# A change to a kernel

A Trainium2 kernel in raw Bass. Each change is traced through the code before it is run; then its result is given, and at the end why.

## The inputs

From the reference program:

~~~python
D_MODEL = 1024
BATCH = 1
SEQ = 512
DEPTH = 2
N_A = DEPTH // 2
N_B = DEPTH - N_A
POOL_WINDOWS = (2, 4, 8, 16)
POOL_GROUP = D_MODEL // len(POOL_WINDOWS)
N_HEADS = 16
HEAD_DIM = 64
N_KV_GROUPS = 4
HEADS_PER_GROUP = N_HEADS // N_KV_GROUPS
CMP_STRIDE = 16
CMP_LEN = 2 * CMP_STRIDE
CMP_HIDDEN = 128
SLC_BLOCK = 64
N_SELECT = 16
WINDOW = 512
Q_BLOCK = 64
N_BRANCH = 3
ROPE_THETA = 500000.0
ROT_DIM = HEAD_DIM // 4
D_FF = 2816
CONV_W = 3
PLE_DIM = 256
EPS = 1e-6
NEG = -1e30
FORCE_SCORE = 1e4
N_Q_HEADS = 8
N_KV_HEADS = 2
GROUP = N_Q_HEADS // N_KV_HEADS
WINDOW_2 = 128
ATTN_BLOCK = WINDOW_2
Q_WIDTH = N_Q_HEADS * HEAD_DIM
KV_WIDTH = N_KV_HEADS * HEAD_DIM
NUM_BUCKETS = 32
MAX_DISTANCE = 128
CONV_CHANNELS = D_MODEL // 2
CONV_WIDTH = 31
EVEN_IN = Q_WIDTH + 2 * KV_WIDTH + 2 * CONV_CHANNELS
EVEN_CAT = Q_WIDTH + CONV_CHANNELS
LRU_WIDTH = D_MODEL
LRU_HEADS = 8
LRU_BLOCK = LRU_WIDTH // LRU_HEADS
LRU_CONV_WIDTH = 4
RG_LRU_C = 8.0
RMS_EPS = 1e-6
LN_EPS = 1e-5
def setup_inputs(seed=0):
    out = dict(first_inputs(seed))
    for name, value in second_inputs(seed + 1).items():
        if name != "x":
            out[name + "_2"] = value
    return out
def setup_inputs(seed=0):
    import zlib
    import numpy as np
    out = dict(_drawn_inputs(seed))
    spreads = {}
    factors = {'norm_kv': 4.431,
     'cmp_pos_k': 8.0,
     'ffn_conv_b': 2.669,
     'norm_ple': 5.079,
     'norm_ffn1_2': 4.685,
     'norm_mix_2': 3.375,
     'norm_ffn2_2': 5.568,
     'attn_sinks_2': 27.675,
     'conv_ln_g_2': 22.066,
     'conv_ln_b_2': 22.727,
     'gate_a_b_2': 47.764,
     'gate_x_b_2': 31.503,
     'norm_final_2': 22.041,
     'conv_b_b_2': 8.0,
     'lru_conv_b_2': 4.387,
     'rel_bias_2': 3.17}
    for name, (base, spread) in spreads.items():
        noise = np.random.default_rng([zlib.crc32(name.encode()), seed]).standard_normal(out[name].shape)
        drawn = base * np.exp(spread * noise) if base else spread * noise
        out[name] = jnp.asarray(drawn.astype(out[name].dtype))
    for name, factor in factors.items():
        out[name] = (out[name] * factor).astype(out[name].dtype)
    return out
~~~

## The kernel

This version passes the check below. Parts that the changes do not touch are left out, as marked.

~~~python
from contextlib import ExitStack
import concourse.bass as bass
import numpy as np
from concourse import mybir
F32 = mybir.dt.float32
F32R = mybir.dt.float32r
BF16 = mybir.dt.bfloat16
I32 = mybir.dt.int32
ALU = mybir.AluOpType
ACT = mybir.ActivationFunctionType
AX = mybir.AxisListType.X
P = 128
T = 512
NT = T // P
D = 1024
ND = D // P
DFF = 2816
NF = DFF // P
HALF_F = NF // 2
SLOT = 16
# ... lines 21 to 23 left out
HD = 64
QK_SCALE = HD ** -0.5
POOL_WINDOWS = (2, 4, 8, 16)
NH = 16
NG = 4
CS = 16
NCMP = T // CS - 1
NC = 32
TAPS = 31
PAD = 3
CC = 4
# ... lines 35 to 64 left out
J0, TILES, SEGS_BEFORE = {}, [], [0]
for _name, _jobs, _tiles, _segs in STAGES:
    J0[_name] = len(TILES)
# ... lines 68 to 73 left out
PREPS = ["up0", "ple0", "kv", "up1", "ple1", "final1", "up2", "mixe", "up3", "up4", "mixo", "up5", "final2"]
GAIN = {"up0": "ffn0", "ple0": "ple0", "kv": "kv", "up1": "ffn1", "ple1": "ple1", "up2": "ffn2", "mixe": "mixe",
        "up3": "ffn3", "up4": "ffn4", "mixo": "mixo", "up5": "ffn5"}
PREP_OF = {n: i for i, n in enumerate(PREPS)}
H_COUNT = {}
_at = 0
for _name in PREPS:
    H_COUNT[_name] = _at
# ... lines 82 to 85 left out
FREE0, _at = {}, 4
for _name, _, _, _ in STAGES:
    FREE0[_name] = _at
    _at += ACC_READS[_name.rstrip("0123456789")]
STAGE_ORDER = []
# ... lines 91 to 100 left out
BAND = P + CS
# ... lines 102 to 108 left out
CS_SHIFTED, CS_DONE = NT + 1 + 2, 2 * NT + 1 + 5 + 1
T_ORDER = (0, 2, 3, 1)
# ... lines 111 to 122 stand in the diff
def use_at(x, kb):
    return sum(NT - k for k in USES[x] if k < kb) * P
# ... lines 125 to 139 left out
def build(nc, a, stop_after=None):
    with ExitStack() as ctx:
        def sb(name, shape, dt=F32, to=ctx):
            return to.enter_context(nc.sbuf_tensor(name, shape, dt))
        def sem(name):
            return ctx.enter_context(nc.semaphore(name))
# ... lines 146 to 153 left out
        h_hi = sb("h_hi", [P, ND, T], F32R)
        h_lo = sb("h_lo", [P, ND, T], F32R)
        w_raw = [sb(f"w_raw{s}", [P, SLOT * P]) for s in range(2)]
        w_hi = [sb(f"w_hi{s}", [P, SLOT * P], F32R) for s in range(2)]
        w_lo = [sb(f"w_lo{s}", [P, SLOT * P], F32R) for s in range(2)]
        vec = sb("vec", [P, NVEC])
        rs = sb("rs", [P, T])
# ... lines 161 to 164 left out
        sq = sb("sq", [P, T])
        silu_g = sb("silu_g", [P, T])
        hid = sb("hid", [P, 2, T])
        ones = sb("ones", [P, P])
        ident = sb("ident", [P, P])
# ... lines 170 to 194 left out
                cw1 = sb("cw1", [P, 2, CS, P], to=sub)
                kvc = sb("kvc", [P, 2, NG * T + 2 * CS], to=sub)
# ... lines 197 to 208 left out
            gates = sb("gates", [P, NT, 48], to=part)
            rs_col = sb("rs_col", [P, NT], to=part)
            cmask = sb("cmask", [P, NT, NC], BF16, to=part)
            cw2 = sb("cw2", [P, 3, HD], to=part)
            cpos_b = sb("cpos_b", [P, 2], to=part)
            rot = sb("rot", [P, P], to=part)
            mask_bf = sb("mask_bf", [P, 2, P], BF16, to=part)
# ... lines 216 to 229 left out
        with ExitStack() as part:
# ... lines 231 to 241 left out
            vz = sb("vz", [P, 2, NT, P], to=part)
            e_rs = sb("e_rs", [P, NT], to=part)
            glu = sb("glu", [P, CC, TAPS - 1 + T], to=part)
            cy = sb("cy", [P, CC, T], to=part)
# ... lines 246 to 250 left out
            sinks = sb("sinks", [P, 8], to=part)
            nsinks = sb("nsinks", [P, 8], to=part)
# ... lines 253 to 261 left out
        bank = [ctx.enter_context(nc.psum_tensor(f"bank{i}", [P, T], F32)) for i in range(8)]
        STAT, CONV_A, CONV_G, MISC, LN = 4, 5, 6, 7, 7
# ... lines 264 to 267 left out
        w_hi_done, w_lo_done = sem("w_hi_done"), sem("w_lo_done")
# ... lines 269 to 271 left out
        acc_free = sem("acc_free")
        x_ready = sem("x_ready")
        h_hi_done, h_lo_done = sem("h_hi_done"), sem("h_lo_done")
        sq_done, sq_added = sem("sq_done"), sem("sq_added")
# ... lines 276 to 284 left out
        pool_u_done, pool_hi_done, pool_lo_done = sem("pool_u_done"), sem("pool_hi_done"), sem("pool_lo_done")
# ... lines 286 to 292 stand in the diff
        gates_done = sem("gates_done")
# ... lines 294 to 306 left out
        kept_a, pv_done = sem("kept_a"), sem("pv_done")
# ... lines 308 to 317 stand in the diff
        lam_vec, lam_act, lgate_done, g_sig = (sem(n) for n in ("lam_vec", "lam_act", "lgate_done", "g_sig"))
# ... lines 319 to 321 left out
        gel_done, y_done, y_hi, y_lo, e_norm, glu_zero = (sem(n) for n in ("gel_done", "y_done", "y_hi", "y_lo", "e_norm", "glu_zero"))
        out_ready, stored = sem("out_ready"), sem("stored")
        fold_set, sq_sum_two = sem("fold_set"), hid[:, 1]
# ... lines 325 to 330 left out
        def col(name, m):
            at = VC[name] + m
            return vec[:, at:at + 1] if isinstance(at, int) else vec[:, bass.ds(at, 1)]
        enabled = STAGE_ORDER if stop_after is None else STAGE_ORDER[:STAGE_ORDER.index(stop_after) + 1]
# ... lines 335 to 339 left out
        def _(sp):
# ... lines 341 to 345 left out
            def load(stage, q, u):
                j = J0[stage] + u
                n = TILES[j] * P
                if j >= 1:
                    sp.wait_ge(w_lo_done, J0[stage] + q - 1)
                sp.dma_start(w_raw[j % 2][:, 0:n], a["w_" + stage][q]).then_inc(w_loaded[j % 2], 16)
            def swap_halves(r):
                sp.wait_ge(acc_free, ROPE_FREE[r])
                for base in (0, HD):
# ... lines 355 to 360 stand in the diff
                n = JOBS_OF[stage]
# ... lines 362 to 367 stand in the diff
                            sp.dma_start(pos_i[:], a["positions"].broadcast_to([P, T])).then_inc(pos_loaded, 16)
                else:
                    pairs(sp, n // 2, lambda i: [load(stage, 2 * i + u, u) for u in range(2)])
            for stage in enabled:
                if stage == "pool":
                    for half in range(2):
                        chunks = slice(half * ND // 2, (half + 1) * ND // 2)
                        sp.dma_start(x[:, chunks], a["x"][:, chunks]).then_inc(x_loaded[half], 16)
                    sp.dma_start(ident[:], a["consts"][:, 0:P]).then_inc(ident_set, 16)
                elif stage in J0:
                    load_all(stage)
                if stage in ("down0", "down1"):
# ... lines 380 to 396 stand in the diff
                    sp.dma_start(relb[:], a["rel_bias"]).then_inc(e_loaded, 16)
                    sp.dma_start(onehot[:], a["onehot"]).then_inc(e_loaded, 16)
                    sp.dma_start(outside[:], a["outside"]).then_inc(e_loaded, 16)
                    sp.dma_start(flip[:], a["consts"][:, 2 * P:3 * P]).then_inc(e_loaded, 16)
                if stage == "einv":
                    sp.wait_ge(diag_vec, 1)
                    sp.dma_start(scratch.ap().rearrange("(h d) -> h d", h=8), diag[:]).then_inc(diag_out, 16)
                    sp.wait_ge(diag_out, 16)
# ... lines 405 to 416 left out
        def _(pe):
            def three(out, wh, wl, mh, ml, first, final):
                pe.matmul(out, wh, mh, start=first, stop=False)
                pe.matmul(out, wh, ml, start=False, stop=False)
                return pe.matmul(out, wl, mh, start=False, stop=final)
            def tile_of(slot, n):
                return w_hi[slot][:, n * P:(n + 1) * P], w_lo[slot][:, n * P:(n + 1) * P]
# ... lines 424 to 451 left out
            def up(n):
                stage = f"up{n}"
                def body(i):
                    for u in range(2):
                        f, slot = 2 * i + u, (J0[stage] + u) % 2
                        pe.wait_ge(w_lo_done, J0[stage] + f + 1)
                        for g in range(2):
                            pe.wait_ge(acc_free, FREE0[stage] + 2 * f + g - 3)
                            for k in range(ND):
                                if u == 0 and g == 0:
                                    pe.wait_ge(h_lo_done, H_COUNT[stage] + k + 1)
# ... lines 463 to 466 left out
                                (stats_of_both if n == 2 else stats)(stage)
# ... lines 468 to 474 stand in the diff
                        pe.wait_ge(w_lo_done, J0[stage] + 4 * i + u + 1)
# ... lines 476 to 484 left out
            def ple(l):
                stage = f"ple{l}"
                pe.wait_ge(x_ready, x_before(stage) + ND - 1)
                def body(i):
                    for u in range(2):
# ... lines 490 to 492 left out
                        for k in range(ND):
                            if u == 0:
                                pe.wait_ge(h_lo_done, H_COUNT[stage] + k + 1)
# ... lines 496 to 499 left out
                        pe.wait_ge(acc_free, FREE0[stage] + 2 * m - 2)
                        pe.wait_ge(p_lo_done, 2 * (l + 1))
                        for k in range(2):
# ... lines 503 to 521 stand in the diff
            def rotate_compressed(width):
                pe.wait_ge(cmp_vec, 2)
                pe.wait_ge(roped, 3)
                pe.matmul(bank[5][:, 0:width], rot[:], hid[:, 0, 0:width], start=True, stop=True).then_inc(rot_done, 1)
            def turn_rs(count):
                pe.wait_ge(rs_done, count)
# ... lines 528 to 571 left out
            def attention_inputs():
# ... lines 573 to 580 left out
                for q in range(2):
                    j = J0["vproj"] + q
                    pe.wait_ge(w_lo_done, j + 1)
                    for kk in range(4):
                        k = 4 * q + kk
                        for t in range(NT):
                            if k == 0:
                                pe.wait_ge(acc_free, FREE0["vproj"] + t - 3)
                            cols = slice(t * P, (t + 1) * P)
                            w = slice(kk * T, (kk + 1) * T)
                            mm = three(bank[t][:], h2_hi[:, k, cols], h2_lo[:, k, cols], w_hi[j % 2][:, w],
                                       w_lo[j % 2][:, w], k == 0, k == ND - 1)
                            if k == ND - 1 or (k == 3 and t == NT - 1):
                                mm.then_inc(seg_done, 1)
# ... lines 595 to 604 stand in the diff
                for i in range(2):
                    for jj in range(CS):
                        blocks = kvc[:, i, 2 * jj:2 * jj + CS * NG * NC + 1:CS]
                        mm = pe.matmul(bank[STAT][:, 256 * i:256 * i + NG * NC + 1], cw1[:, i, jj], blocks,
                                       start=jj == 0, stop=jj == CS - 1)
                    mm.then_inc(cmp_mm, 1)
                pe.wait_ge(acc_free, FREE0["gates"] + 1)
# ... lines 612 to 615 left out
                def cscores(c):
                    pe.wait_ge(roped, 6 + c)
# ... lines 618 to 621 left out
                    mm.then_inc(cs_mm, 1)
                def cmasks():
# ... lines 624 to 630 stand in the diff
                          taps_in[:, 0, PAD:PAD + NG * NC], start=True, stop=True)
                for g in range(NG):
                    at = PAD + g * P
                    mm = pe.matmul(bank[MISC][:, P + g * HD:P + (g + 1) * HD], taps_in[:, 1, at:at + P], cw2[:, 2],
                                   start=True, stop=True)
                mm.then_inc(cmp_mm, 1)
                for q in range(1, 4):
                    def after(n):
# ... lines 639 to 642 left out
                        if n == 7:
                            cscores(4)
# ... lines 645 to 651 stand in the diff
                def compressed_turned():
                    for t in range(NT):
                        pe.wait_ge(cs_vec, CS_DONE + t // 2)
                        for g in range(NG):
                            mm = pe.transpose(bank[4 + t][:, g * P:(g + 1) * P], e4[:, t, g * P:(g + 1) * P], ident[:])
                        mm.then_inc(cs_turned, 1)
                def qk(u, i):
                    s, b, g = unit(u)
                    t = T_ORDER[i]
                    n, cols = (t + 1) * P, slice(t * P, (t + 1) * P)
# ... lines 662 to 739 left out
            def even():
                for q in range(6):
                    dense("ein", q, h_hi, h_lo, h_lo_done, H_COUNT["mixe"],
                          after=lambda n: stats("mixe") if n == 0 else None)
# ... lines 744 to 755 left out
                pe.wait_ge(acc_free, FREE0["einv"])
                pe.wait_ge(diag_vec, 1)
                pe.wait_ge(diag_in, 16)
                for i in range(4):
                    pe.matmul(bank[FLIP_BANKS[i]][:], flip[:], ebias[:, 2 * i:2 * i + 2].rearrange("p h s -> p (h s)"),
                              start=True, stop=True).then_inc(flipped, 1)
                part_of(bank[4][:], ND)
                def turn_values():
# ... lines 764 to 770 stand in the diff
                    lo, n = (0, P) if t == 0 else ((t - 1) * P, 2 * P)
                    cols = slice(2 * P - n, 2 * P)
                    if u == 0 and t == 0:
                        pe.wait_ge(bias_kept, 4)
                        pe.wait_ge(ident_kept, 1)
                        pe.wait_ge(k_kept, 2)
# ... lines 777 to 780 left out
                    pe.matmul(out, ident_r[:], eb_lo[:, u, cols], start=False, stop=False)
                    pe.matmul(out, eq[:, r, t * P:(t + 1) * P], kz[:, half, lo:lo + n], start=False, stop=True).then_inc(qk_done, 1)
                def turn(u, x):
                    if x == 0:
# ... lines 785 to 790 stand in the diff
                            mm = pe.transpose(bank[4 + x][:, to:to + P], eprobs[u % 3][:, t, at:at + P], ident[:])
                    mm.then_inc(turned, 1)
                def pv(u, x):
                    r, half = u // 2, u % 2
                    if half == 0 and x == 0:
# ... lines 796 to 802 stand in the diff
                        mm = pe.matmul(bank[6][:, kb * P:kb * P + n], vz[:, half, kb], eturned[u % 3][:, at:at + n],
                                       start=half == 0 and kb == 0, stop=half == 1 and kb == NT - 1, skip_group_check=True)
                    mm.then_inc(pv_done, 1)
                def taps(first, last):
                    for tap in range(first, min(last, PE_TAPS)):
                        if tap == 0:
                            pe.wait_ge(taps_made, 1)
                            pe.wait_ge(glu_zero, 1)
                            pe.wait_ge(glu_done, CC)
                        mm = pe.matmul(bank[MISC][:], tap_diag[:, tap], glu[:, CC - 1, tap:tap + T], start=tap == 0,
                                       stop=tap == PE_TAPS - 1)
                        if tap == PE_TAPS - 1:
# ... lines 815 to 821 stand in the diff
                        if i:
                            pe.wait_ge(ln_sq, c + 1)
                        mm = pe.matmul(bank[LN][:], ones[:], (cy[:, c], squares_of[c])[i], start=c == 0, stop=c == CC - 1)
# ... lines 825 to 937 left out
        def _(act):
            def split_w(j, count=None, segs=None):
                if j >= n_jobs:
                    return
                act.wait_ge(w_loaded[j % 2], 16 * (j // 2 + 1) if count is None else count)
                if j >= 2:
                    act.wait_ge(seg_done, SEGS_BEFORE[j - 1] if segs is None else segs)
                n = TILES[j] * P
                act.activation(w_hi[j % 2][:, 0:n], w_raw[j % 2][:, 0:n], ACT.Copy).then_inc(w_hi_done, 1)
# ... lines 947 to 1243 left out
            def residual(stage):
                nxt = NEXT_PREP[stage]
                for q in range(4):
                    split_w(J0[stage] + q + 1)
# ... lines 1248 to 1253 stand in the diff
                        root("mixe")
                    if c < 4:
                        act.wait_ge(acc_free, FREE0["ein"] + 2 * c + 2)
# ... lines 1257 to 1264 stand in the diff
                    act.activation(eb_hi[:, 2 * i:2 * i + 2].rearrange("p h s -> p (h s)"), bank[FLIP_BANKS[i]][:], ACT.Copy,
                                   scale=1.0 / QK_SCALE).then_inc(bias_hi, 1)
                split_w(J0["wout1"])
                act.wait_ge(zeroed, 2)
# ... lines 1269 to 1275 stand in the diff
                    act.wait_ge(nmax_done, u + 1)
                    if u >= 3:
                        act.wait_ge(turned, 2 * (u - 2))
                    for t in range(NT):
                        n = P if t == 0 else 2 * P
                        act.activation(eprobs[u % 3][:, t, 2 * P - n:], bank[t][:, 0:n], ACT.Exp, bias=st[:, 1, t:t + 1],
                                       scale=QK_SCALE, accum_out=st[:, 2, t:t + 1]).then_inc(exp_done, 1)
                    act.activation(st[:, 0], st[:, 1], ACT.Exp, bias=sinks[:, u:u + 1]).then_inc(exp_done, 1)
# ... lines 1284 to 1442 left out
        def _(dve):
            def split_w(j, count=None):
                if j >= n_jobs:
                    return
                dve.wait_ge(w_hi_done, j + 1 if count is None else count)
                n = TILES[j] * P
                dve.tensor_tensor(w_lo[j % 2][:, 0:n], w_raw[j % 2][:, 0:n], w_hi[j % 2][:, 0:n].bitcast(F32),
                                  ALU.subtract).then_inc(w_lo_done, 1)
# ... lines 1451 to 1583 left out
            def lo_of_two(m):
                hi, lo = input_of(2, m)
# ... lines 1586 to 1604 left out
            def ple(l):
                stage, nxt = f"ple{l}", NEXT_PREP[f"ple{l}"]
                j0, s0 = J0[stage], SEG0[stage]
                if l == 1:
                    dve.memset(eps_two[:], EPS * EPS).then_inc(fold_set, 1)
                    dve.memset(eps_ones[:], EPS).then_inc(fold_set, 1)
# ... lines 1611 to 1621 stand in the diff
                    u = m % 2
                    dve.wait_ge(seg_done, s0 + 2 * m + 1)
                    dve.tensor_tensor(ple_t[:, u], bank[2 * u][:], rs[:], ALU.mult).then_inc(acc_free, 1)
# ... lines 1625 to 1627 left out
                    dve.wait_ge(acc_free, FREE0[stage] + 2 * m + 2)
# ... lines 1629 to 1642 left out
                dve.scalar_tensor_tensor(out=h2_lo[:, m], in0=x[:, m], scalar=col("kv", m),
                                         in1=h2_hi[:, m].bitcast(F32), op0=ALU.mult, op1=ALU.subtract).then_inc(h2_lo_done, 1)
# ... lines 1645 to 1672 left out
            def rope_start(r, acc):
                if r >= 2:
                    dve.wait_ge(roped, r - 1)
                if r < 5:
                    dve.tensor_tensor(hid[:, r % 2], acc, rs[:], ALU.mult).then_inc(acc_free, 1)
                else:
                    dve.scalar_tensor_tensor(out=hid[:, r % 2], in0=acc, scalar=QK_SCALE, in1=rs[:], op0=ALU.mult,
                                             op1=ALU.mult).then_inc(acc_free, 1)
            def rope_end(r, out):
# ... lines 1682 to 1692 left out
                if r == 4:
                    for half in range(2):
# ... lines 1695 to 1701 stand in the diff
                for half in range(2):
                    src, to = slice(half * HD, (half + 1) * HD), slice((1 - half) * HD, (2 - half) * HD)
# ... lines 1704 to 1714 left out
            def attention_inputs():
# ... lines 1716 to 1723 left out
                for q in range(4):
                    for n in (2 * q, 2 * q + 1):
                        dve.wait_ge(seg_done, SEG0["kproj"] + n + 1)
                        if n < 4:
# ... lines 1728 to 1737 stand in the diff
                                rope_end(r - 2, kT[:, r - 2])
                            rope_start(r, bank[n % 4][:])
                        query_in_lo(n)
                    split_w(J0["kproj"] + q + 2)
# ... lines 1742 to 1747 left out
                for t in range(NT):
                    dve.wait_ge(seg_done, SEG0["vproj"] + t + 2)
                    dve.wait_ge(v_hi_done, t + 1)
                    dve.scalar_tensor_tensor(out=vst[:, t, :, :, HD:P], in0=bank[t][:].rearrange("p (b g d) -> p b g d", b=2, g=NG),
                                             scalar=rs_col[:, t:t + 1], in1=vst[:, t, :, :, 0:HD].bitcast(F32),
# ... lines 1753 to 1759 stand in the diff
                key_lows(3)
                dve.wait_ge(seg_done, SEG0["gates"] + 2)
                dve.tensor_tensor(gates[:], bank[3][:, 0:NT * 3 * NH].rearrange("p (t g) -> p t g", t=NT),
                                  rs_col[:].unsqueeze(2).broadcast_to([P, NT, 3 * NH]), ALU.mult).then_inc(acc_free, 1)
# ... lines 1764 to 1769 left out
                dve.tensor_copy(hid[:, 0, 0:NG * NC], bank[MISC][:, 0:NG * NC]).then_inc(cmp_vec, 1)
                dve.tensor_copy(vcm[:], bank[MISC][:, P:P + NG * HD].rearrange("p (g d) -> p g d", g=NG)).then_inc(cmp_vec, 1)
                for n in range(2 * 4):
                    if n % 2 == 0 and n:
                        split_w(J0["qproj"] + n // 2 + 1)
                    dve.wait_ge(seg_done, SEG0["qproj"] + n + 1)
                    if n == 1:
# ... lines 1777 to 1783 stand in the diff
                query_end(6)
# ... lines 1785 to 1788 left out
            def attention():
                dve.wait_ge(gates_done, 1)
                count = 0
                def step(ins):
# ... lines 1793 to 1881 left out
            def residual(stage):
# ... lines 1883 to 1889 left out
            def final():
# ... lines 1891 to 1895 left out
                for t in range(NT):
                    dve.tensor_scalar(hid[:, 0, t * P:(t + 1) * P], ident[:], rs[:, NT + t:NT + t + 1], None, ALU.mult)\
                        .then_inc(fold_set, 1)
                dve.wait_ge(stat_done, n + 2)
                for m in range(ND):
# ... lines 1901 to 1922 stand in the diff
                    split_w(J0["ein"] + q + 1)
                    if q == 0:
                        norm_factors("mixe")
                    for n in (2 * q, 2 * q + 1):
# ... lines 1927 to 1929 left out
                        dve.tensor_tensor(to, bank[n % 4][:], rs[:], ALU.mult).then_inc(acc_free, 1)
                    if q < 4:
                        dve.wait_ge(glu_sig, q + 1)
                        dve.tensor_tensor(glu[:, q, TAPS - 1:], hid[:, q % 2], taps_in[:, q % 2, PAD:], ALU.mult)\
                            .then_inc(glu_done, 1)
                    if q == 4:
# ... lines 1936 to 1944 stand in the diff
                    rows = slice(half * HD, (half + 1) * HD)
                    dve.tensor_tensor(kz[rows, half], bank[0][rows], rs[rows], ALU.mult).then_inc(k_kept, 1)
                dve.wait_ge(k_kept, 2)
                dve.sem_inc(acc_free, 1)
                for i in range(4):
                    dve.wait_ge(bias_hi, i + 1)
                    pair = slice(2 * i, 2 * i + 2)
# ... lines 1952 to 1958 stand in the diff
                def maxima(u, ts):
                    st = estat[:, u % 2]
                    for t in ts:
                        dve.wait_ge(qk_done, 4 * u + t + 1)
                        dve.tensor_reduce(st[:, 0, t:t + 1], bank[t][:, 0:P if t == 0 else 2 * P], AX, ALU.max, negate=True)\
# ... lines 1964 to 1970 stand in the diff
                    dve.wait_ge(exp_done, 5 * (u + 1))
                    if u >= 2:
                        dve.wait_ge(e_norm, 4 * (u - 1))
                    dve.tensor_tensor(st[:, 2], st[:, 2], st[:, 0], ALU.add).then_inc(fac_done, 1)
                    dve.wait_ge(fac_done, 2 * u + 1)
                    dve.reciprocal(st[:, 3], st[:, 2]).then_inc(fac_done, 1)
                def keep_o(r):
                    dve.wait_ge(o_hi_done, ND + r + 1)
                    dve.tensor_tensor(e_lo[:, r], bank[6][:], e_hi[:, r].bitcast(F32), ALU.subtract)\
                        .then_inc(o_lo_done, 1)
                for u in range(E_UNITS + 4):
# ... lines 1982 to 1989 stand in the diff
                    else:
# ... lines 1991 to 2001 stand in the diff
                                                     op0=ALU.mult, op1=ALU.add).then_inc(ln_vec, 1)
                    if u == LN_AT[1]:
# ... lines 2004 to 2010 stand in the diff
                        for c in range(CC):
                            dve.wait_ge(ln_hi, c + 1)
                            dve.tensor_tensor(e_lo[:, CC + c], cy[:, c], e_hi[:, CC + c].bitcast(F32), ALU.subtract)\
                                .then_inc(ln_lo, 1)
            def lam_factors():
                lam = vec[:, VC["lam"]:VC["lam"] + ND]
                count = 0
                def step(ins):
# ... lines 2019 to 2171 left out
        def _(pool):
# ... lines 2173 to 2225 left out
            def attention():
# ... lines 2227 to 2237 left out
                for r in range(4):
                    rows = slice(32 * r, 32 * (r + 1))
                    src = vcm[rows, r % 2::2].unsqueeze(2).broadcast_to([32, 2, 2, HD])
                    hi, to = (vcw[rows, r::4, at:at + HD].rearrange("p (i j) d -> p i j d", i=2) for at in (0, HD))
# ... lines 2242 to 2265 left out
            def even():
                pool.wait_ge(h_lo_done, H_COUNT["mixe"] + 1)
                pool.memset(kz[:], 0.0).then_inc(zeroed, 1)
                pool.memset(vz[:], 0.0).then_inc(zeroed, 1)
                at = VC["cb_w"] + CC - 1
# ... lines 2271 to 2276 stand in the diff
                        e = eprobs[u % 3][:, t, P if t == 0 else 0:]
                        pool.tensor_scalar(e, e, estat[:, u % 2, 3, t:t + 1], 1.0, ALU.mult, ALU.mult).then_inc(e_norm, 1)
# ... lines 2279 to 2345 left out
    half = HD // 8
    for base in (0, HD):
# ... lines 2348 to 2359 left out
        count = np.minimum(np.arange(BAND) + 1, w).astype(np.float32)
# ... lines 2361 to 2365 left out
    end = CS * np.arange(NC) + 2 * CS - 1
# ... lines 2367 to 2402 left out
    cols = lambda v: np.asarray(v).reshape(-1, P).T
# ... lines 2404 to 2428 left out
    kv = a["w_kv"]
# ... lines 2430 to 2442 left out
    glu = np.stack([ga, gb], 1).transpose(0, 2, 1, 3, 4).reshape(4, P, SLOT * P)
# ... lines 2444 to 2451 left out
    gates = np.stack([a["gate_a_w_2"][0], a["gate_x_w_2"][0]])
# ... lines 2453 to 2480 left out
~~~

## The check

Each version is built for the chip and then run in the instruction-level simulator with its race detector on. The run must end, and the outputs must be finite and agree with the reference within bounds. A version can fail by a data race, a semaphore race, a deadlock, NaN or inf, wrong values, a read of memory that it has not written, or a refusal by the build. The simulator fills memory that was never written with NaN and refuses most reads of bytes that still belong to an earlier tile.

## Change 1, to the kernel above

~~~diff
--- before.py
+++ after.py
@@ -111,12 +111,23 @@
 USES = ((0,), (1,), (2, 3))
 SLOTS = 4
 CS_BANKS = (2, 3, 4, 7)
-FLIP_BANKS = (5, 6, 7, 3)
+FLIP_BANKS = (1, 2, 7, 3)
+ACC_BANKS = {1: 5, 2: 6}
+Q_BANKS = (0, 1, 6)
 E_UNITS = 8
 E_SPANS = (4 * P, 3 * P)
 PE_TAPS = 21
-TAPS_AT, TAPS_EACH, LN_AT = 0, 5, (6, 8)
+TAPS_AT, TAPS_EACH, LN_AT = 0, 6, (5, 7)
 UNITS = 2 * NH
+FIRST_TAPS, EIN_TAPS = 8, {2: 8, 3: 8, 4: 8, 5: 7}
+TAP_STEPS = [(1, _t) for _t in range(FIRST_TAPS)]
+for _t in range(TAPS - 1 - FIRST_TAPS):
+    TAP_STEPS += [(1, FIRST_TAPS + _t), (2, _t)]
+TAP_STEPS += [(2, _t) for _t in range(TAPS - 1 - FIRST_TAPS, TAPS - 1)]
+TAP_STEPS += [(CC - 1, _t) for _t in range(PE_TAPS, TAPS)]
+TAP_PLACE = {_s: _i for _i, _s in enumerate(TAP_STEPS)}
+IN_BANK = sum(EIN_TAPS.values()) + 6
+MOVED_AT = {_c: 1 + max(_i for _i, _s in enumerate(TAP_STEPS[:IN_BANK]) if _s[0] == _c) for _c in (1, 2)}
 LAM_STEPS = 18
 def use_span(x):
     return sum(NT - kb for kb in USES[x]) * P
@@ -286,7 +297,6 @@
         aux_loaded, pos_loaded = sem("aux_loaded"), sem("pos_loaded")
         trig_step, sin_done = sem("trig_step"), sem("sin_done")
         h2_hi_done, h2_lo_done = sem("h2_hi_done"), sem("h2_lo_done")
-        kvc_done = sem("kvc_done")
         rot_in, rot_done, cos_mul, sin_mul, roped = (
             [sem("rot_in0"), sem("rot_in1")], sem("rot_done"), sem("cos_mul"), sem("sin_mul"), sem("roped"))
         rs_turned, rs_col_done = sem("rs_turned"), sem("rs_col_done")
@@ -308,10 +318,12 @@
         o_hi_done, o_lo_done = sem("o_hi_done"), sem("o_lo_done")
         e_loaded, diag_mm, diag_vec, diag_out, diag_in, flipped, bias_kept = (
             sem(n) for n in ("e_loaded", "diag_mm", "diag_vec", "diag_out", "diag_in", "flipped", "bias_kept"))
-        glu_sig, glu_done, y_seed, y_tap, y_made = (sem(n) for n in ("glu_sig", "glu_done", "y_seed", "y_tap", "y_made"))
+        glu_sig, glu_done, y_seed, y_tap, y_tap_first, y_made = (
+            sem(n) for n in ("glu_sig", "glu_done", "y_seed", "y_tap", "y_tap_first", "y_made"))
+        y_part, part_of_tap = sem("y_part"), (sq[:], silu_g[:])
         v_turned = sem("v_turned")
         bias_hi, ident_kept, taps_made, zeroed = sem("bias_hi"), sem("ident_kept"), sem("taps_made"), sem("zeroed")
-        k_kept, v_kept, sinks_neg = sem("k_kept"), sem("v_kept"), sem("sinks_neg")
+        k_kept, v_kept = sem("k_kept"), sem("v_kept")
         ln_mm, ln_vec, ln_sq, ln_act, ln_hi, ln_lo = (
             sem(n) for n in ("ln_mm", "ln_vec", "ln_sq", "ln_act", "ln_hi", "ln_lo"))
         r_seed, r_tap, rc_hi, rc_lo = (sem(n) for n in ("r_seed", "r_tap", "rc_hi", "rc_lo"))
@@ -355,6 +367,16 @@
                     low, high = slice(base, base + ROT_HALF), slice(base + ROT_HALF, base + 2 * ROT_HALF)
                     sp.dma_start(partner_of[r % 2][low], hid[high, r % 2]).then_inc(rot_in[r % 2], 16)
                     sp.dma_start(partner_of[r % 2][high], hid[low, r % 2]).then_inc(rot_in[r % 2], 16)
+            def load_attention_tables():
+                for i, n in enumerate(("cmp_w1_k", "cmp_w1_v")):
+                    sp.dma_start(cw1[:, i], a[n]).then_inc(aux_loaded, 16)
+                for i, n in enumerate(("cmp_w2_k", "cmp_w2_k", "cmp_w2_v")):
+                    sp.dma_start(cw2[:, i], a[n]).then_inc(aux_loaded, 16)
+                for i, n in enumerate(("cmp_pos_k", "cmp_pos_v")):
+                    sp.dma_start(kvc[:, i, NG * T:], a[n]).then_inc(aux_loaded, 16)
+                sp.dma_start(rot[:], a["consts"][:, P:2 * P]).then_inc(aux_loaded, 16)
+                sp.dma_start(mask_bf[:], a["mask_bf"]).then_inc(aux_loaded, 16)
+                sp.dma_start(cmask[:], a["cmask"]).then_inc(aux_loaded, 16)
             SWAPS = {("vproj", 1): (0, 1), ("gates", 0): (2, 3), ("qproj", 3): (5, 6), ("wout0", 0): (7, 8),
                      ("wout0", 1): (9, 10, 11, 12)}
             def load_all(stage):
@@ -362,6 +384,8 @@
                 if n < 8 or stage == "ple0":
                     for q in range(n):
                         load(stage, q, q)
+                        if (stage, q) == ("kproj", 1):
+                            load_attention_tables()
                         for r in SWAPS.get((stage, q), ()):
                             swap_halves(r)
                         if stage == "ple0" and q == 4 and "kproj" in enabled:
@@ -380,17 +404,6 @@
                     l = int(stage[-1])
                     sp.wait_ge(hid_done, NF * (l + 1))
                     sp.dma_start(taps_in[:, :, PAD:], a["p"][l]).then_inc(p_loaded, 16)
-                if stage == "ple0" and "kproj" in enabled:
-                    sp.wait_ge(w_lo_done, J0["ple0"] + 4)
-                    for i, n in enumerate(("cmp_w1_k", "cmp_w1_v")):
-                        sp.dma_start(cw1[:, i], a[n]).then_inc(aux_loaded, 16)
-                    for i, n in enumerate(("cmp_w2_k", "cmp_w2_k", "cmp_w2_v")):
-                        sp.dma_start(cw2[:, i], a[n]).then_inc(aux_loaded, 16)
-                    for i, n in enumerate(("cmp_pos_k", "cmp_pos_v")):
-                        sp.dma_start(kvc[:, i, NG * T:], a[n]).then_inc(aux_loaded, 16)
-                    sp.dma_start(rot[:], a["consts"][:, P:2 * P]).then_inc(aux_loaded, 16)
-                    sp.dma_start(mask_bf[:], a["mask_bf"]).then_inc(aux_loaded, 16)
-                    sp.dma_start(cmask[:], a["cmask"]).then_inc(aux_loaded, 16)
                 if stage == "ein":
                     sp.wait_ge(seg_done, SEG0["ein"])
                     sp.dma_start(sinks[:], a["sinks"].broadcast_to([P, 8])).then_inc(e_loaded, 16)
@@ -468,7 +481,7 @@
                 pairs(pe, NF // 2, body, peel=1)
             def down(n):
                 stage, nxt = f"down{n}", NEXT_PREP[f"down{n}"]
-                pe.wait_ge(acc_free, FREE0[stage])
+                pe.wait_ge(acc_free, FREE0[stage] - 2)
                 def body(i):
                     for u in range(4):
                         m, half, slot = 2 * i + u // 2, u % 2, (J0[stage] + u) % 2
@@ -503,19 +516,19 @@
                             mm = three(bank[2 * u + 1][:], *tile_of(slot, ND + k), p_hi[:, k], p_lo[:, k], k == 0, k == 1)
                         mm.then_inc(seg_done, 1)
                 pairs(pe, ND // 2, body, peel=1)
-            def dense(stage, q, hi, lo, ready, base, residual=None, after=None, chunks=ND, banks=4):
+            def dense(stage, q, hi, lo, ready, base, residual=None, after=None, chunks=ND, banks=(0, 1, 2, 3)):
                 j = J0[stage] + q
                 pe.wait_ge(w_lo_done, j + 1)
                 for g in range(2):
                     n = 2 * q + g
                     if residual is None:
-                        pe.wait_ge(acc_free, FREE0[stage] + n + 1 - banks)
+                        pe.wait_ge(acc_free, FREE0[stage] + n + 1 - len(banks))
                     elif n >= 4:
                         pe.wait_ge(x_ready, x_before(residual) + n - 3)
                     for k in range(ND):
                         if n == 0 and k < chunks:
                             pe.wait_ge(ready, base + k + 1)
-                        mm = three(bank[n % banks][:], *tile_of(j % 2, g * ND + k), hi[:, k], lo[:, k], k == 0, k == ND - 1)
+                        mm = three(bank[banks[n % len(banks)]][:], *tile_of(j % 2, g * ND + k), hi[:, k], lo[:, k], k == 0, k == ND - 1)
                     mm.then_inc(seg_done, 1)
                     if after is not None:
                         after(n)
@@ -595,10 +608,9 @@
                 j = J0["gates"]
                 pe.wait_ge(w_lo_done, j + 1)
                 pe.wait_ge(h_lo_done, H_COUNT["kv"] + ND)
-                pe.wait_ge(acc_free, FREE0["gates"] - 1)
                 for k in range(ND):
                     w = slice(k * 3 * NH, (k + 1) * 3 * NH)
-                    mm = three(bank[2][0:3 * NH, :], w_hi[j % 2][:, w], w_lo[j % 2][:, w], h_hi[:, k], h_lo[:, k],
+                    mm = three(bank[6][0:3 * NH, :], w_hi[j % 2][:, w], w_lo[j % 2][:, w], h_hi[:, k], h_lo[:, k],
                                k == 0, k == ND - 1)
                 mm.then_inc(seg_done, 1)
                 pe.wait_ge(acc_free, FREE0["kproj"] + 4)
@@ -624,7 +636,7 @@
                     for t in range(NT):
                         pe.matmul(bank[CS_BANKS[t]][:], mask_bf[:, 0], cmask[:, t].unsqueeze(1).broadcast_to([P, NH, NC]),
                                   start=False, stop=False, skip_group_check=True)
-                dense("qproj", 0, h_hi, h_lo, h_lo_done, H_COUNT["kv"], banks=2)
+                dense("qproj", 0, h_hi, h_lo, h_lo_done, H_COUNT["kv"], banks=Q_BANKS)
                 pe.wait_ge(cmp_act, 6)
                 pe.wait_ge(cmp_vec, 1)
                 pe.matmul(bank[MISC][:, 0:NG * NC], cw2[:, 0:2].rearrange("p a d -> p (a d)"),
@@ -645,7 +657,7 @@
                             cmasks()
                             for c in range(5, ND):
                                 cscores(c)
-                    dense("qproj", q, h_hi, h_lo, h_lo_done, H_COUNT["kv"], after=after, banks=2)
+                    dense("qproj", q, h_hi, h_lo, h_lo_done, H_COUNT["kv"], after=after, banks=Q_BANKS)
             def attention():
                 spare = 1 - J0["wout0"] % 2
                 p_hi_ring, p_lo_ring = w_hi[spare], w_lo[spare]
@@ -764,7 +776,7 @@
                     pe.wait_ge(acc_free, FREE0["einv"] + 2)
                     for t in range(NT):
                         cols = slice(t * P, (t + 1) * P)
-                        mm = pe.transpose(bank[6][:, cols], hid[:, 0, cols], ident[:])
+                        mm = pe.transpose(bank[4][:, cols], hid[:, 0, cols], ident[:])
                     mm.then_inc(v_turned, 1)
                 def qk(u, t):
                     r, half = u // 2, u % 2
@@ -785,6 +797,10 @@
                         pe.wait_ge(e_norm, 4 * (u + 1))
                     if u >= 1:
                         pe.wait_ge(kept_a, 2 * (u - 1) + x + 1)
+                    elif x == 0:
+                        pe.wait_ge(v_kept, 2)
+                    else:
+                        pe.wait_ge(y_tap, MOVED_AT[1])
                     for kb in (2 * x, 2 * x + 1):
                         for t in range(kb, min(kb + 2, NT)):
                             to, at = (kb % 2 * 2 + t - kb) * P, P if t == kb else 0
@@ -796,7 +812,7 @@
                         if r:
                             pe.wait_ge(o_lo_done, ND + r)
                         else:
-                            pe.wait_ge(v_kept, 2)
+                            pe.wait_ge(y_tap, MOVED_AT[2])
                     pe.wait_ge(kept_a, 2 * u + x + 1)
                     for kb in (2 * x, 2 * x + 1):
                         n, at = min(2, NT - kb) * P, x * 4 * P + kb % 2 * 2 * P
@@ -815,7 +831,8 @@
                             mm.then_inc(y_made, 1)
                 def layer_sums(i):
                     if i == 0:
-                        pe.wait_ge(y_tap, 3 * (TAPS - 1) + TAPS - PE_TAPS)
+                        pe.wait_ge(y_tap_first, TAPS - 1)
+                        pe.wait_ge(y_tap, len(TAP_STEPS))
                     else:
                         pe.wait_ge(ln_vec, CC)
                     for c in range(CC):
@@ -1248,6 +1265,15 @@
                     for g in range(2):
                         prepare(nxt, 2 * q + g)
             def even():
+                def first_products(start, end):
+                    for tap in range(start, end):
+                        if tap == 0:
+                            act.wait_ge(glu_zero, 1)
+                            act.wait_ge(sq_added, 9 * (PREP_OF["mixe"] + 1))
+                        if tap >= 2:
+                            act.wait_ge(y_tap_first, tap - 1)
+                        act.activation(part_of_tap[tap % 2], glu[:, 0, tap:tap + T], ACT.Copy, scale=col("cb_w", tap * CC))\
+                            .then_inc(y_part, 1)
                 for c in range(6):
                     split_w(J0["ein"] + c + 1)
                     if c == 0:
@@ -1257,8 +1283,11 @@
                         act.activation(taps_in[:, c % 2, PAD:], taps_in[:, c % 2, PAD:], ACT.Sigmoid).then_inc(glu_sig, 1)
                     if 1 <= c < 4:
                         act.wait_ge(glu_done, c)
-                        act.activation(cy[:, c - 1], glu[:, c - 1, TAPS - 1:], ACT.Identity, bias=col("cb_b", c - 1),
+                        to = cy[:, 0] if c == 1 else bank[ACC_BANKS[c - 1]][:]
+                        act.activation(to, glu[:, c - 1, TAPS - 1:], ACT.Identity, bias=col("cb_b", c - 1),
                                        scale=col("cb_w", (TAPS - 1) * CC + c - 1)).then_inc(y_seed, 1)
+                    if c >= 1:
+                        first_products(6 * (c - 1), 6 * c)
                 act.activation(ident_r[:], ident[:], ACT.Copy).then_inc(ident_kept, 1)
                 for i in range(4):
                     act.wait_ge(flipped, i + 1)
@@ -1269,7 +1298,7 @@
                 act.wait_ge(v_turned, 1)
                 for half in range(2):
                     cols = slice(half * HD, (half + 1) * HD)
-                    act.activation(vz[:, half, :, cols], bank[6][:].rearrange("p (t q) -> p t q", t=NT)[:, :, cols], ACT.Copy)\
+                    act.activation(vz[:, half, :, cols], bank[4][:].rearrange("p (t q) -> p t q", t=NT)[:, :, cols], ACT.Copy)\
                         .then_inc(v_kept, 1)
                 def exps(u):
                     st = estat[:, u % 2]
@@ -1611,11 +1640,11 @@
                     one, two = VC["final1"], VC["ffn2"]
                     dve.tensor_tensor(gain_two[:], vec[:, one:one + ND], vec[:, two:two + ND], ALU.mult).then_inc(fold_set, 1)
                     dve.wait_ge(fold_set, 3)
-                split_w(j0 + 1)
                 for k in range(2):
                     dve.wait_ge(p_hi_done, 2 * l + k + 1)
                     dve.tensor_tensor(p_lo[:, k], taps_in[:, k, PAD:], p_hi[:, k].bitcast(F32), ALU.subtract)\
                         .then_inc(p_lo_done, 1)
+                split_w(j0 + 1)
                 norm_factors(stage)
                 split_w(j0 + 2)
                 for m in range(ND):
@@ -1695,7 +1724,8 @@
                         rows = slice(half * HD, (half + 1) * HD)
                         ins = dve.tensor_tensor(out[rows, :, half, 0:NCMP], t[rows, half::2], c[rows, half::2, 0:NCMP],
                                                 ALU.add)
-                        ins.then_inc(roped if half else kvc_done, 1)
+                        if half:
+                            ins.then_inc(roped, 1)
                 else:
                     dve.tensor_tensor(out, t, c, ALU.add).then_inc(roped, 1)
             def key_lows(r):
@@ -1728,10 +1758,11 @@
                             for half in range(2):
                                 src = slice(half * HD, (half + 1) * HD)
                                 g = 2 * (n % 2) + half
-                                dve.tensor_tensor(kvc[0:HD, n // 2, g * T:(g + 1) * T], bank[n % 4][src], rs[src], ALU.mult).then_inc(kvc_done, 1)
+                                dve.tensor_tensor(kvc[0:HD, n // 2, g * T:(g + 1) * T], bank[n % 4][src], rs[src], ALU.mult)
                                 ins = dve.tensor_tensor(kvc[HD:P, n // 2, g * T:(g + 1) * T - 1], bank[n % 4][src, 1:T],
                                                         rs[src, 1:T], ALU.mult)
-                                ins.then_inc(acc_free if half else kvc_done, 1)
+                                if half:
+                                    ins.then_inc(acc_free, 1)
                         else:
                             r = n - 4
                             if r >= 2:
@@ -1753,7 +1784,7 @@
                                              op0=ALU.mult, op1=ALU.subtract).then_inc(acc_free, 1)
                 key_lows(0)
                 dve.wait_ge(seg_done, SEG0["gates"] + 1)
-                dve.tensor_copy(sq[0:3 * NH], bank[2][0:3 * NH]).then_inc(acc_free, 1)
+                dve.tensor_copy(sq[0:3 * NH], bank[6][0:3 * NH]).then_inc(acc_free, 1)
                 key_lows(1)
                 split_w(J0["qproj"])
                 key_lows(2)
@@ -1777,7 +1808,7 @@
                         rope_end(4, kcT)
                     if n >= 2:
                         query_end(n - 2)
-                    rope_start(n + 5, bank[n % 2][:])
+                    rope_start(n + 5, bank[Q_BANKS[n % len(Q_BANKS)]][:])
                     if 3 <= n < 7:
                         query_lo(2 * (n - 3))
                         query_lo(2 * (n - 3) + 1)
@@ -1901,22 +1932,23 @@
                     dve.scalar_tensor_tensor(out=x[:, m], in0=x[:, m], scalar=col("final2", m), in1=bank[CONV_A][:],
                                              op0=ALU.mult, op1=ALU.mult).then_inc(out_ready, 1)
             def even():
-                todo = [(0, tap) for tap in range(TAPS - 1)]
-                todo += [(c, tap) for tap in range(TAPS - 1) for c in (1, 2)] + [(CC - 1, tap) for tap in range(PE_TAPS, TAPS)]
-                place = {step: i for i, step in enumerate(todo)}
                 tapped_now = 0
-                def conv_taps(count, end=3 * (TAPS - 1)):
+                def conv_taps(count, end=2 * (TAPS - 1)):
                     nonlocal tapped_now
                     count = min(count, end - tapped_now)
-                    for c, tap in todo[tapped_now:tapped_now + count]:
-                        if (c, tap - 1) in place:
-                            dve.wait_ge(y_tap, place[c, tap - 1] + 1)
+                    for i in range(tapped_now, tapped_now + count):
+                        c, tap = TAP_STEPS[i]
+                        if (c, tap - 1) in TAP_PLACE:
+                            dve.wait_ge(y_tap, TAP_PLACE[c, tap - 1] + 1)
                         else:
                             dve.wait_ge(glu_zero, 1)
                             dve.wait_ge(glu_done, c + 1)
                             dve.wait_ge(y_seed, c + 1)
-                        dve.scalar_tensor_tensor(out=cy[:, c], in0=glu[:, c, tap:tap + T], scalar=col("cb_w", tap * CC + c),
-                                                 in1=cy[:, c], op0=ALU.mult, op1=ALU.add).then_inc(y_tap, 1)
+                        held = c in ACC_BANKS and i < MOVED_AT[c]
+                        acc = bank[ACC_BANKS[c]][:] if held else cy[:, c]
+                        out = acc if held and i < MOVED_AT[c] - 1 else cy[:, c]
+                        dve.scalar_tensor_tensor(out=out, in0=glu[:, c, tap:tap + T], scalar=col("cb_w", tap * CC + c),
+                                                 in1=acc, op0=ALU.mult, op1=ALU.add).then_inc(y_tap, 1)
                     tapped_now += count
                 dve.memset(glu[:, :, 0:TAPS - 1], 0.0).then_inc(glu_zero, 1)
                 for q in range(6):
@@ -1936,9 +1968,9 @@
                         dve.wait_ge(e_loaded, 16 * 5)
                         dve.wait_ge(diag_mm, 1)
                         dve.tensor_tensor(diag[:], bank[MISC][0:8, 0:BLOCK_F + 1], outside[:], ALU.add).then_inc(diag_vec, 1)
-                        dve.tensor_scalar(nsinks[:], sinks[:], -1.0, None, ALU.mult).then_inc(sinks_neg, 1)
-                    if q >= 1:
-                        conv_taps(8 if q < 5 else 6)
+                        dve.tensor_scalar(nsinks[:], sinks[:], -1.0, None, ALU.mult).then_inc(diag_vec, 1)
+                    if q in EIN_TAPS:
+                        conv_taps(EIN_TAPS[q])
                 dve.wait_ge(zeroed, 1)
                 dve.wait_ge(seg_done, SEG0["einv"] + 1)
                 for half in range(2):
@@ -1952,7 +1984,7 @@
                     dve.scalar_tensor_tensor(out=eb_lo[:, pair].rearrange("p h s -> p (h s)"), in0=bank[FLIP_BANKS[i]][:],
                                              scalar=1.0 / QK_SCALE, in1=eb_hi[:, pair].rearrange("p h s -> p (h s)").bitcast(F32),
                                              op0=ALU.mult, op1=ALU.subtract).then_inc(bias_kept, 1)
-                conv_taps(5)
+                conv_taps(6)
                 dve.wait_ge(seg_done, SEG0["einv"] + 2)
                 dve.tensor_tensor(hid[:, 0], bank[4][:], rs[:], ALU.mult).then_inc(acc_free, 1)
                 split_w(J0["wout1"])
@@ -1964,7 +1996,7 @@
                             .then_inc(max_done, 1)
                     if NT - 1 in ts:
                         dve.wait_ge(max_done, 4 * u + 4)
-                        dve.wait_ge(sinks_neg, 1)
+                        dve.wait_ge(diag_vec, 2)
                         dve.tensor_scalar(st[:, 1], st[:, 0], QK_SCALE, nsinks[:, u:u + 1], ALU.mult, ALU.min).then_inc(nmax_done, 1)
                 def factor(u):
                     st = estat[:, u % 2]
@@ -1982,8 +2014,8 @@
                     now = u < E_UNITS
                     if now:
                         maxima(u, (0, 1))
-                    all_taps = len(todo) if u >= LN_AT[0] - 1 else 3 * (TAPS - 1)
-                    if u >= 5 and u % 2 == 1 and u != LN_AT[1] + 1:
+                    all_taps = len(TAP_STEPS) if u >= LN_AT[0] - 1 else 2 * (TAPS - 1)
+                    if u >= 5 and u % 2 == 1:
                         conv_taps(1, all_taps)
                         keep_o((u - 5) // 2)
                         conv_taps(3, all_taps)
@@ -1991,11 +2023,11 @@
                         conv_taps(4, all_taps)
                     if now:
                         maxima(u, (2, 3))
-                    conv_taps(4, len(todo) if u >= LN_AT[0] - 1 else 3 * (TAPS - 1))
+                    conv_taps(4, all_taps)
                     if now:
                         factor(u)
                     if u == LN_AT[0]:
-                        conv_taps(len(todo), len(todo))
+                        conv_taps(len(TAP_STEPS), len(TAP_STEPS))
                         dve.wait_ge(ln_mm, 1)
                         for c in range(CC):
                             dve.scalar_tensor_tensor(out=cy[:, c], in0=bank[LN][:], scalar=-1.0 / (CC * P), in1=cy[:, c],
@@ -2004,7 +2036,6 @@
                         dve.wait_ge(ln_act, 1)
                         dve.reciprocal(rs[:], rs[:]).then_inc(ln_vec, 1)
                         dve.wait_ge(ln_vec, CC + 1)
-                        keep_o((u - 4) // 2)
                         for c in range(CC):
                             dve.tensor_tensor(cy[:, c], cy[:, c], rs[:], ALU.mult).then_inc(ln_vec, 1)
                     if u == LN_AT[1] + 1:
@@ -2271,6 +2302,14 @@
                 taps = vec[:, at:at + CC * (PE_TAPS - 1) + 1:CC].unsqueeze(2).broadcast_to([P, PE_TAPS, P])
                 pool.tensor_tensor(tap_diag[:], ident[:].unsqueeze(1).broadcast_to([P, PE_TAPS, P]), taps, ALU.mult)\
                     .then_inc(taps_made, 1)
+                pool.wait_ge(glu_zero, 1)
+                pool.wait_ge(glu_done, 1)
+                pool.wait_ge(y_seed, 1)
+                for tap in range(TAPS - 1):
+                    pool.wait_ge(y_part, tap + 1)
+                    if tap:
+                        pool.wait_ge(y_tap_first, tap)
+                    pool.tensor_tensor(cy[:, 0], cy[:, 0], part_of_tap[tap % 2], ALU.add).then_inc(y_tap_first, 1)
                 for u in range(E_UNITS):
                     pool.wait_ge(fac_done, 2 * u + 2)
                     for t in range(NT):
~~~

### Trace

1. Hunks in order.
 - Constants: FLIP_BANKS becomes (1,2,7,3); new ACC_BANKS 5/6, Q_BANKS (0,1,6), TAPS_EACH 6, LN_AT (5,7), TAP_STEPS, MOVED_AT.
 - Semaphores: `kvc_done` and `sinks_neg` removed; `y_tap_first`, `y_part` and `part_of_tap` = sq, silu_g added.
 - SP: attention tables move from after ple0 to after kproj load 1.
 - PE: `down` waits 2 less; `dense` takes a bank tuple; gates go to bank 6 with one wait dropped; value transposes go to bank 4; `turn`, `pv` and `layer_sums` get new waits.
 - ACT: `first_products`; seeds for channels 1 and 2 go into banks 5 and 6.
 - DVE: ple order, kvc increments, gates and query banks, conv taps, `diag_vec` twice, `keep_o` places.
 - Pool: 30 adds into cy[:, 0].

2. Tap list by hand. Indices 0..7 are (1,0..7). Indices 8..51 alternate (1,8+t),(2,t) for t = 0..21. Indices 52..59 are (2,22..29), and 60..69 are (3,21..30), so the length is 70. EIN_TAPS sums to 31 and IN_BANK is 37. Among indices 0..36 the last of channel 1 is 36 and the last of channel 2 is 35, so MOVED_AT is {1: 37, 2: 36}. In `conv_taps`, index 36 has `held` true and `i < MOVED_AT[c] - 1` false, so it reads bank 5 and writes cy[:, 1]. Index 38 reads cy[:, 1]. Every step waits `TAP_PLACE[c, tap - 1] + 1` on `y_tap`, so the handover is ordered.

3. Are the seeds present before the first taps? ACT at c = 2 seeds bank 5 and `y_seed` becomes 2; at c = 3 it seeds bank 6 and it becomes 3. DVE at q = 2 takes (1,0) after `y_seed` 2; at q = 3 index 9 is (2,0), needing 3. ACT at c = 2 waits `acc_free` FREE0+6, which DVE supplies in q = 2 before its taps, and `glu_done` 2 from q = 1. No cycle there. The writes are fp32, a 4-byte dtype as the Trainium skill on PSUM requires of these engines, and each tap has at most one PSUM input.

4. Who else touches banks 5 and 6 while they accumulate? Ein `dense` uses 0..3, stats 4, diag 7. Flips have left 5 and 6, and value transposes have left 6. The first new writer of bank 5 is `turn(0, 1)`, which waits `y_tap` 37; of bank 6, `pv(0, 0)`, which waits 36. DVE reaches 31 + 6 = 37 before the second einv read, with no dependence on `turn`. Both bank conflicts close on those waits.

5. Flip banks 1 and 2: ein n = 9, 10 land there. PE waits `acc_free` FREE0["einv"] first, so all ein reads are over. Then `qk(0, 0)` waits `bias_kept` 4, covering the DVE reads, which follow ACT's through `bias_hi`. Bank 0 is the key projection and is not a flip bank.

6. Bank 4 values: `turn_values` waits FREE0["einv"] + 2, meaning DVE has read bank 4 into hid. ACT copies it out with `v_kept` 2, and `turn(0, 0)` waits `v_kept` 2. `pv` lost that wait, yet PE passed it earlier in the same stream, so vz is ready.

7. Channel 0: does the ACT/Pool pair lose or overwrite a product? Tap 0 goes to sq, 1 to silu_g, and 2 to sq after `y_tap_first` 1, when the add of tap 0 is done. Tap 29 waits 28, when the add of tap 27, same buffer, is done. ACT runs 0..5 at c = 1 up to 24..29 at c = 5, total 30. Pool waits `y_part` tap+1 and its own previous add. The seed is covered by `y_seed` 1 and the pad by `glu_zero`.

8. Are sq and silu_g free at c = 1? ACT has passed `glu_done` 1, which DVE raises after `norm_factors("mixe")`, hence after the stat matmul. `sq_added` 9·8 = 72 is an extra wait; its increments are in left-out lines. The next LN users come after `layer_sums(0)`, which waits `y_tap_first` 30. Whether 72 is exactly reached cannot be shown from the printed lines.

9. Could Pool delay make a cycle? `e_norm` for u = 0 now follows 30 adds. Those need DVE's `glu_zero` and `glu_done` 1 and, of ACT, its ein iterations only, which precede exps. ACT in turn waits Pool at tap ≥ 2; Pool's earlier memsets and tap_diag need nothing from later ACT work. No cycle.

10. Attention loop counts on DVE: 37, then u = 0 gives 45, u = 1 gives 53, u = 2 gives 60 (limit 60), u = 3 nothing, u = 4 gives 68, u = 5 gives 70. PE taps at 6 per unit finish 21 within four units, against five before; LN moves one unit earlier to match. `keep_o` runs at u = 5, 7, 9, 11 with r = 0, 1, 2, 3, each once. At u = 5 LN waits `ln_mm` after `factor(5)`, the same place in the body as before.

11. `diag_vec`: value 1 is always the diag write and 2 the nsinks write, both from in-order DVE. SP and PE wait 1, maxima waits 2. No ambiguous meeting.

12. Query banks: n waits FREE0 + n − 2. n = 0 (bank 0) needs all vproj reads; n = 2 (bank 6) needs FREE0["qproj"], so the gates read of bank 6 is past; n = 7 (bank 1) needs n = 4 read. DVE reads `Q_BANKS[n % 3]`, matching. Later users of bank 6 follow `roped` waits up to 13, after the last `rope_start`.

13. Gates in bank 6 without a wait: vproj uses 0..3, rotation 5, compression 4 and 7. The bank of `turn_rs` is left out, so a clash there cannot be argued. The following transposes wait FREE0["gates"] + 1, which still covers vproj reads because DVE counts in order.

14. `kvc_done`: no printed wait used it. PE reads kvc after `acc_free` FREE0["kproj"] + 4, raised by the last DVE write of each n on a strict FIFO engine. The tables now load after `w_lo_done` J0["kproj"], later than before, and into columns the DVE writes do not touch.

15. `down` with FREE0 − 2: `up` cycles four accumulators, so the two outstanding reads are the last tile's. The bank expression of `down` is left out; m = 0 and 1 alternating over low banks fits the margin, and later halves need the hidden tiles. The ple reorder only puts p_lo ahead of a weight split; `p_hi_done` comes from ACT's left-out order.

16. Forecast: the riskiest new access is the DVE accumulation in banks 5 and 6 next to PE's transposes and products, and it closes on `pe.wait_ge(y_tap, MOVED_AT[1])` and `MOVED_AT[2]`. The remaining doubt lies in left-out lines (`sq_added` total, `down` banks, `turn_rs` bank). No printed line leads to a failure, so a pass is expected.

Verdict before the run: it passes the check (chance of passing: 79 in 100).

### Result

The version passed the check. It also gave the right result on a Trainium2 chip.

## Why change 1 passed

A near version failed with a data race:

~~~text
PsumBankConflict: PSUM bank conflict (core 0): DVE READ(bank6) and the earlier PE WRITE(bank6) both use PSUM bank 6, partitions 0-31, and nothing orders them: the earlier instruction is PE instruction #7650 and engine DVE is only synchronized with PE instructions through #7639.
Prior Instruction I-6203 :  PE Matmult out=[dt.float32@bank6_set+384:[[512, 128], [1, 128]]] in=[dt.float32@eturned2_set+768:[[896, 128], [1, 128]], dt.float32@vz_set+896:[[1024, 128], [1, 128]]] start_tensor_calc=False stop_tensor_calc=True tile_size=(128, 128) tile_position=(0, 0)  update:S[pv_done]++1
[cut]
~~~

From that version to this one:

~~~diff
--- before.py
+++ after.py
@@ -2016,5 +2016,5 @@
                         maxima(u, (0, 1))
                     all_taps = len(TAP_STEPS) if u >= LN_AT[0] - 1 else 2 * (TAPS - 1)
-                    if u >= 5 and u % 2 == 1 and u != LN_AT[1] + 1:
+                    if u >= 5 and u % 2 == 1:
                         conv_taps(1, all_taps)
                         keep_o((u - 5) // 2)
@@ -2037,5 +2037,4 @@
                         dve.reciprocal(rs[:], rs[:]).then_inc(ln_vec, 1)
                         dve.wait_ge(ln_vec, CC + 1)
-                        keep_o((u - 4) // 2)
                         for c in range(CC):
                             dve.tensor_tensor(cy[:, c], cy[:, c], rs[:], ALU.mult).then_inc(ln_vec, 1)
~~~

`keep_o(r)` reads bank 6 on DVE and raises `o_lo_done`; PE's next `pv` group waits `o_lo_done` at `ND + r` before overwriting that bank. So each r must be kept exactly once. With `LN_AT = (5, 7)`, the only call left is under `if u >= 5 and u % 2 == 1:`, giving u = 5, 7, 9, 11 for r = 0, 1, 2, 3.

The near version still had `u != LN_AT[1] + 1` and `keep_o((u - 4) // 2)` in the u = 7 block. There `LN_AT[1] + 1` is 8, which is even, so the guard excludes nothing, and u = 7 called `keep_o(1)` twice. The first call raises the count that frees bank 6 for r = 2; the second reads bank 6 again on an already met `o_hi_done` wait.

The message fits: `eturned2` with `vz_set+896` is half 1, kb 3 of unit 5, so r = 2, and DVE's read is unordered with it. The DVE instruction is not named, but since the guard excluded nothing, the second `keep_o(1)` is the only thing the repair took away. In the old kernel `LN_AT = (6, 8)` made the guard skip u = 9 and the block at u = 8 keep r = 2, so each r was kept once.

The rule comes from the code; the Trainium skill says engines sharing a PSUM bank and quadrant must be kept apart by semaphores.

The trace in hindsight. The forecast was right. Step 10 decides it: `keep_o` "runs at u = 5, 7, 9, 11 with r = 0, 1, 2, 3, each once", which is exactly what the near version broke, though the step did not go on to the `o_lo_done` wait that depends on it. One sentence of step 2 is too wide: not every tap waits on `y_tap`, since the first listed tap of each channel, (1,0), (2,0) and (3,21), waits `glu_zero`, `glu_done` and `y_seed` instead; the handover it argues for is still ordered. Steps 8, 13 and 15 rested on left-out lines: the `sq_added` total, the `turn_rs` bank and the `down` banks, where "fits the margin" was a guess. The pass settles those three for the simulated program, and the chip gave the right result in its run.

To carry over. When a change moves a constant that both a guard and a special block use to place a once-per-group read, list the calls for every trip and check each group is read once, because an extra call reads a PSUM bank its semaphore has already released.
